# Final combine, norm and store stage reworked from sets of three tiles to a per-tile pipeline with a private buffer pair for every tile

A Trainium2 kernel in raw Bass, reviewed for correctness before it was run.

## The reference

~~~python
import jax
import jax.numpy as jnp
from jax import lax
import numpy as np
D_MODEL = 1024
BATCH = 1
SEQ = 1024
DEPTH = 2
DEC_BATCH = 8
DEC_SEQ = 8
PAST_LEN = 256
PAGE_SIZE = 128
N_A = DEPTH // 2
N_B = DEPTH - N_A
CONV_WIDTH = 3
WINDOWS = (128, 512, 2048)
DILATIONS = (1, 4, 16)
N_ATTN_GROUPS = 3
HEADS_PER_GROUP = 8
HEAD_DIM = D_MODEL // HEADS_PER_GROUP
N_KV_HEADS = HEADS_PER_GROUP
KV_WIDTH = N_KV_HEADS * HEAD_DIM
Q_WIDTH = N_ATTN_GROUPS * HEADS_PER_GROUP * HEAD_DIM
WINDOW_MAX = max(WINDOWS)
ROPE_THETA = 10000.0
MOE_GROUPS = 4
EXPERTS_PER_GROUP = 4
N_EXPERTS = MOE_GROUPS * EXPERTS_PER_GROUP
EXPERT_TOP_K = 2
D_EXPERT = D_MODEL // 2
EXPERT_BLOCK = 128
RMS_EPS = 1e-6
NEG_BIG = -1e30
kernel_name = 'yoco_shortconv_dilated_swa_hmoe_step'
def rmsnorm(x, g):
    xf = x.astype(jnp.float32)
    y = xf * lax.rsqrt(jnp.mean(xf * xf, axis=-1, keepdims=True) + RMS_EPS)
    return (y * g.astype(jnp.float32)).astype(x.dtype)
def rope(x, pos):
    half = HEAD_DIM // 2
    inv_freq = jnp.power(jnp.float32(ROPE_THETA), -jnp.arange(half, dtype=jnp.float32) / half)
    ang = pos.astype(jnp.float32)[:, None] * inv_freq[None, :]
    shape = (1, pos.shape[0]) + (1,) * (x.ndim - 3) + (half,)
    cos = jnp.cos(ang).reshape(shape)
    sin = jnp.sin(ang).reshape(shape)
    xf = x.astype(jnp.float32)
    x1, x2 = xf[..., :half], xf[..., half:]
    return jnp.concatenate([x1 * cos - x2 * sin, x2 * cos + x1 * sin], axis=-1).astype(x.dtype)
def short_conv_mixer(xn, prev, w_in, conv_k, w_out):
    s = xn.shape[1]
    c_gate, b_gate, hid = jnp.split(xn @ w_in, 3, axis=-1)
    u = c_gate * hid
    ucat = jnp.concatenate([prev.astype(u.dtype), u], axis=1)
    conv = conv_k[0] * ucat[:, 0:s]
    for i in range(1, CONV_WIDTH):
        conv = conv + conv_k[i] * ucat[:, i:i + s]
    y = (b_gate * conv) @ w_out
    return y, ucat[:, s:]
def shared_kv(h, g, w_kv, pos):
    b, s, _ = h.shape
    k, v = jnp.split(rmsnorm(h, g) @ w_kv, 2, axis=-1)
    k = rope(k.reshape(b, s, N_KV_HEADS, HEAD_DIM), pos)
    return k, v.reshape(b, s, N_KV_HEADS, HEAD_DIM)
def dilated_attention_prompt(q, k, v, dilation, window):
    b, s, h, c = q.shape
    span = window // dilation
    unit = dilation * span
    sp = -(-s // unit) * unit
    n_blk = sp // unit
    def to_blocks(t):
        t = jnp.pad(t, ((0, 0), (0, sp - s), (0, 0), (0, 0)))
        t = t.reshape(b, sp // dilation, dilation, h, c).transpose(0, 2, 1, 3, 4)
        return t.reshape(b, dilation, n_blk, span, h, c)
    def with_prev(t):
        prev = jnp.pad(t[:, :, :-1], ((0, 0), (0, 0), (1, 0), (0, 0), (0, 0), (0, 0)))
        return jnp.concatenate([prev, t], axis=3)
    qb = to_blocks(q)
    kc = with_prev(to_blocks(k))
    vc = with_prev(to_blocks(v))
    scores = jnp.einsum('brnqhc,brnkhc->brnhqk', qb, kc).astype(jnp.float32)
    qi = jnp.arange(span)[:, None] + span
    kj = jnp.arange(2 * span)[None, :]
    rel = qi - kj
    band = (rel >= 0) & (rel <= span)
    has_prev = (jnp.arange(n_blk)[:, None, None] > 0) | (kj[None] >= span)
    mask = band[None] & has_prev
    scores = jnp.where(mask[None, None, :, None], scores, NEG_BIG)
    lse = jax.nn.logsumexp(scores, axis=-1)
    p = jnp.exp(scores - lse[..., None])
    out = jnp.einsum('brnhqk,brnkhc->brnqhc', p.astype(v.dtype), vc)
    out = out.reshape(b, dilation, sp // dilation, h, c).transpose(0, 2, 1, 3, 4).reshape(b, sp, h, c)[:, :s]
    lse = lse.transpose(0, 1, 2, 4, 3).reshape(b, dilation, sp // dilation, h)
    lse = lse.transpose(0, 2, 1, 3).reshape(b, sp, h)[:, :s]
    return out, lse
def dilated_attention_sample(q, k_all, v_all, n_past, dilation, window):
    b, n, h, c = q.shape
    span = window // dilation
    idx = n_past + jnp.arange(n)[:, None] - dilation * jnp.arange(span + 1)[None, :]
    valid = idx >= 0
    flat = jnp.maximum(idx, 0).reshape(-1)
    kg = jnp.take(k_all, flat, axis=1).reshape(b, n, span + 1, h, c)
    vg = jnp.take(v_all, flat, axis=1).reshape(b, n, span + 1, h, c)
    scores = jnp.einsum('bnhc,bnjhc->bnhj', q, kg).astype(jnp.float32)
    scores = jnp.where(valid[None, :, None, :], scores, NEG_BIG)
    lse = jax.nn.logsumexp(scores, axis=-1)
    p = jnp.exp(scores - lse[..., None])
    out = jnp.einsum('bnhj,bnjhc->bnhc', p.astype(v_all.dtype), vg)
    return out, lse
def merge_by_denominator(outs, lses):
    w = jax.nn.softmax(jnp.stack(lses, axis=0), axis=0)
    return jnp.einsum('gbsh,gbshc->bshc', w.astype(outs[0].dtype), jnp.stack(outs, axis=0))
def routed_expert_ffn(t, expert, gate, w1, w3, w2):
    n_tok, d = t.shape
    n_exp = w1.shape[0]
    n_assign = expert.size
    flat_e = expert.reshape(-1)
    flat_tok = jnp.arange(n_assign, dtype=jnp.int32) // expert.shape[1]
    flat_gate = gate.reshape(-1)
    order = jnp.argsort(flat_e)
    se, stok, sgate = flat_e[order], flat_tok[order], flat_gate[order]
    counts = jax.ops.segment_sum(jnp.ones_like(flat_e), flat_e, num_segments=n_exp)
    padded = (counts + EXPERT_BLOCK - 1) // EXPERT_BLOCK * EXPERT_BLOCK
    pad_end = jnp.cumsum(padded)
    pad_start = pad_end - padded
    start = jnp.cumsum(counts) - counts
    slot = pad_start[se] + jnp.arange(n_assign, dtype=jnp.int32) - start[se]
    n_blocks = -(-(n_assign + n_exp * (EXPERT_BLOCK - 1)) // EXPERT_BLOCK)
    n_slots = n_blocks * EXPERT_BLOCK
    slot_tok = jnp.full((n_slots,), n_tok, jnp.int32).at[slot].set(stok)
    slot_gate = jnp.zeros((n_slots,), gate.dtype).at[slot].set(sgate)
    block_expert = jnp.minimum(
        jnp.searchsorted(pad_end, jnp.arange(n_blocks, dtype=jnp.int32) * EXPERT_BLOCK, side='right'),
        n_exp - 1)
    t_pad = jnp.concatenate([t, jnp.zeros((1, d), t.dtype)], axis=0)
    xs = t_pad[slot_tok].reshape(n_blocks, EXPERT_BLOCK, d)
    def expert_block(args):
        xb, e = args
        return (jax.nn.silu(xb @ w1[e]) * (xb @ w3[e])) @ w2[e]
    ys = lax.map(expert_block, (xs, block_expert)).reshape(n_slots, d)
    ys = ys * slot_gate[:, None].astype(ys.dtype)
    return jnp.zeros((n_tok + 1, d), t.dtype).at[slot_tok].add(ys)[:n_tok]
def hierarchical_moe(xn, wg, bg, we, be, w1, w3, w2):
    b, s, d = xn.shape
    t = xn.reshape(b * s, d)
    pg = jax.nn.softmax((t @ wg).astype(jnp.float32) + bg.astype(jnp.float32), axis=-1)
    gp, gi = lax.top_k(pg, 1)
    le = ((t @ we).astype(jnp.float32) + be.astype(jnp.float32)).reshape(b * s, MOE_GROUPS, EXPERTS_PER_GROUP)
    le = jnp.take_along_axis(le, gi[:, :, None], axis=1)[:, 0]
    ev, ei = lax.top_k(jax.nn.softmax(le, axis=-1), EXPERT_TOP_K)
    gate = gp * ev / jnp.sum(ev, axis=-1, keepdims=True)
    expert = gi * EXPERTS_PER_GROUP + ei
    return routed_expert_ffn(t, expert, gate, w1, w3, w2).reshape(b, s, d)
def setup_inputs(seed: int = 0) -> dict:
    key = jax.random.key(seed)
    ks = jax.random.split(key, 24)
    def nrm(k, shape, scale):
        return jax.random.normal(k, shape, jnp.float32) * scale
    w_buf = min(WINDOW_MAX, PAST_LEN)
    return {
        'x_prompt': nrm(ks[0], (BATCH, SEQ, D_MODEL), 1.0),
        'x_sample': nrm(ks[1], (DEC_BATCH, DEC_SEQ, D_MODEL), 1.0),
        'cache_k': nrm(ks[2], (DEC_BATCH, w_buf, N_KV_HEADS, HEAD_DIM), 1.0),
        'cache_v': nrm(ks[3], (DEC_BATCH, w_buf, N_KV_HEADS, HEAD_DIM), 1.0),
        'state_conv': nrm(ks[4], (N_A, DEC_BATCH, CONV_WIDTH - 1, D_MODEL), 1.0),
        'norm_mix': 1.0 + nrm(ks[5], (DEPTH, D_MODEL), 0.02),
        'norm_ffn': 1.0 + nrm(ks[6], (DEPTH, D_MODEL), 0.02),
        'norm_kv': 1.0 + nrm(ks[7], (D_MODEL,), 0.02),
        'norm_final': 1.0 + nrm(ks[8], (D_MODEL,), 0.02),
        'conv_w_in': nrm(ks[9], (N_A, D_MODEL, 3 * D_MODEL), D_MODEL ** -0.5),
        'conv_kernel': nrm(ks[10], (N_A, CONV_WIDTH, D_MODEL), CONV_WIDTH ** -0.5),
        'conv_w_out': nrm(ks[11], (N_A, D_MODEL, D_MODEL), D_MODEL ** -0.5),
        'attn_w_q': nrm(ks[12], (N_B, D_MODEL, Q_WIDTH), D_MODEL ** -0.5),
        'attn_w_kv': nrm(ks[13], (D_MODEL, 2 * KV_WIDTH), D_MODEL ** -0.5),
        'attn_w_o': nrm(ks[14], (N_B, KV_WIDTH, D_MODEL), KV_WIDTH ** -0.5),
        'router_group_w': nrm(ks[15], (DEPTH, D_MODEL, MOE_GROUPS), D_MODEL ** -0.5),
        'router_group_b': nrm(ks[16], (DEPTH, MOE_GROUPS), 0.01),
        'router_expert_w': nrm(ks[17], (DEPTH, D_MODEL, N_EXPERTS), D_MODEL ** -0.5),
        'router_expert_b': nrm(ks[18], (DEPTH, N_EXPERTS), 0.01),
        'expert_w1': nrm(ks[19], (DEPTH, N_EXPERTS, D_MODEL, D_EXPERT), D_MODEL ** -0.5),
        'expert_w3': nrm(ks[20], (DEPTH, N_EXPERTS, D_MODEL, D_EXPERT), D_MODEL ** -0.5),
        'expert_w2': nrm(ks[21], (DEPTH, N_EXPERTS, D_EXPERT, D_MODEL), D_EXPERT ** -0.5),
    }
def reference(x_prompt, x_sample, cache_k, cache_v, state_conv, norm_mix, norm_ffn, norm_kv,
              norm_final, conv_w_in, conv_kernel, conv_w_out, attn_w_q, attn_w_kv, attn_w_o,
              router_group_w, router_group_b, router_expert_w, router_expert_b,
              expert_w1, expert_w3, expert_w2):
    def forward(x, pos, conv_prev, attend):
        b, s, _ = x.shape
        h = x
        conv_states = []
        k = v = None
        for layer in range(DEPTH):
            xn = rmsnorm(h, norm_mix[layer])
            if layer < N_A:
                y, st = short_conv_mixer(xn, conv_prev[layer], conv_w_in[layer],
                                         conv_kernel[layer], conv_w_out[layer])
                conv_states.append(st)
            else:
                if layer == N_A:
                    k, v = shared_kv(h, norm_kv, attn_w_kv, pos)
                j = layer - N_A
                q = (xn @ attn_w_q[j]).reshape(b, s, N_ATTN_GROUPS, HEADS_PER_GROUP, HEAD_DIM)
                q = rope(q, pos) * (HEAD_DIM ** -0.5)
                o = attend(q, k, v)
                y = o.reshape(b, s, KV_WIDTH) @ attn_w_o[j]
            h = h + y
            h = h + hierarchical_moe(rmsnorm(h, norm_ffn[layer]), router_group_w[layer],
                                     router_group_b[layer], router_expert_w[layer],
                                     router_expert_b[layer], expert_w1[layer],
                                     expert_w3[layer], expert_w2[layer])
        return rmsnorm(h, norm_final), jnp.stack(conv_states, axis=0), k, v
    def attend_prompt(q, k, v):
        outs, lses = [], []
        for g in range(N_ATTN_GROUPS):
            o, l = dilated_attention_prompt(q[:, :, g], k, v, DILATIONS[g], WINDOWS[g])
            outs.append(o)
            lses.append(l)
        return merge_by_denominator(outs, lses)
    def attend_sample(q, k, v):
        n_past = cache_k.shape[1]
        k_all = jnp.concatenate([cache_k.astype(k.dtype), k], axis=1)
        v_all = jnp.concatenate([cache_v.astype(v.dtype), v], axis=1)
        outs, lses = [], []
        for g in range(N_ATTN_GROUPS):
            o, l = dilated_attention_sample(q[:, :, g], k_all, v_all, n_past, DILATIONS[g], WINDOWS[g])
            outs.append(o)
            lses.append(l)
        return merge_by_denominator(outs, lses)
    b_p, s_p, d_p = x_prompt.shape
    pos_p = jnp.arange(s_p, dtype=jnp.int32)
    conv_zero = jnp.zeros((N_A, b_p, CONV_WIDTH - 1, d_p), x_prompt.dtype)
    y_prompt, conv_p, k_p, v_p = forward(x_prompt, pos_p, conv_zero, attend_prompt)
    keep = min(WINDOW_MAX, s_p)
    k_p = k_p[:, s_p - keep:]
    v_p = v_p[:, s_p - keep:]
    pos_s = PAST_LEN + jnp.arange(x_sample.shape[1], dtype=jnp.int32)
    y_sample, conv_s, k_s, v_s = forward(x_sample, pos_s, state_conv, attend_sample)
    return (y_prompt, y_sample, k_p, v_p, conv_p, k_s, v_s, conv_s)
_drawn_inputs = setup_inputs
def setup_inputs(seed=0):
    import zlib
    import numpy as np
    out = dict(_drawn_inputs(seed))
    spreads = {}
    factors = {'norm_kv': 2.85, 'norm_final': 2.98, 'router_group_b': 3.779, 'router_expert_b': 3.31}
    for name, (base, spread) in spreads.items():
        noise = np.random.default_rng([zlib.crc32(name.encode()), seed]).standard_normal(out[name].shape)
        drawn = base * np.exp(spread * noise) if base else spread * noise
        out[name] = jnp.asarray(drawn.astype(out[name].dtype))
    for name, factor in factors.items():
        out[name] = (out[name] * factor).astype(out[name].dtype)
    return out
~~~

## The kernel before

This version passed the check below.

Parts that the change does not touch are left out, as marked.

~~~python
import math
from contextlib import ExitStack
import numpy as np
import concourse.bass as bass
from concourse import mybir
F32 = mybir.dt.float32
F32R = mybir.dt.float32r
I32 = mybir.dt.int32
ALU = mybir.AluOpType
ACT = mybir.ActivationFunctionType
AX = mybir.AxisListType
D = 1024
SEQ = 1024
DEC_B, DEC_S = 8, 8
NSMP = DEC_B * DEC_S
NTOK = SEQ + NSMP
P = 128
TILES = (NTOK + P - 1) // P
NPAD = TILES * P
DK = D // P
PAST = 256
WINDOW_KEYS = 128
GROUPS = 3
HEADS = 8
HD = 128
NE = 16
EG = 4
DE = 512
EPS = 1e-6
NEG = -1e30
SCALE = HD ** -0.5
CONV = 3
MBLK = (2 * NTOK + NE * (P - 1)) // P
CHUNKS = [(0, 384), (384, 384), (768, NTOK - 768)]
C2P = SEQ - 768
UW = SEQ + CONV - 1
US = DEC_S + CONV - 1
ROUTE = EG + NE
ONE = 1
def begin(eng, *sems):
    for s in sems:
        for one in s if isinstance(s, list) else [s]:
# ... lines 43 to 50 left out
class Ctx:
    def __init__(self, nc, tag=""):
        self.nc, self.stack, self.tag, self.used = nc, ExitStack(), tag, 0
    def sb(self, name, shape, dt=F32):
        self.used += math.prod(shape[1:])
        return self.stack.enter_context(self.nc.sbuf_tensor(self.tag + name, shape, dt))
    def ps(self, name, shape, dt=F32):
        return self.stack.enter_context(self.nc.psum_tensor(self.tag + name, shape, dt))
    def close(self):
        self.stack.close()
def stage_conv(nc, G, A, M, F, layer, R):
    S = G.sem
# ... lines 63 to 74 left out
    SLICE = DK * 3 * P
    raw = flat_h[:, 0:SLICE].rearrange("p (k c n) -> p k c n", k=DK, c=3)
    UB = UW + DEC_B * US
# ... lines 78 to 87 left out
    NC = len(CHUNKS)
    EARLY = (0, 1)
    LATE = (2, 3, 4, 7, 5, 6)
    POOL_LOW = (2,)
    HIGH = {k: n + 1 for n, k in enumerate(EARLY + LATE)}
    DVE_LOW = EARLY + tuple(k for k in LATE if k not in POOL_LOW)
    ORDER = list(range(TILES - 2)) + [TILES - 1, TILES - 2]
    TAIL = NTOK - P * (TILES - 1)
# ... lines 96 to 100 left out
    def weight(f):
        return first if f == 0 else raw
    def gain(k):
        return G.gcol[:, GAIN_MIX0, k:k + 1]
    def hist_view(u):
# ... lines 106 to 111 left out
    with nc.Block() as block:
        @block.sync
        def _(sp):
# ... lines 115 to 125 left out
            sp.wait_ge(tr_ok, 3)
            sp.wait_ge(sq, 3)
            load(1)
            sp.wait_ge(tr_ok, 6)
            sp.wait_ge(sq, 6)
            load_out(2, 3, 5, 8)
            for f in range(2, DK):
# ... lines 133 to 140 left out
            sp.wait_ge(last_ok, DK)
            sp.dma_start(A["o_conv"], M.last[:, :, :]).then_inc(stored, 16)
            for k in (2, 4):
                sp.wait_ge(*out_low_of(k))
# ... lines 145 to 150 left out
            for n in range(TILES - 1):
                F.store(sp, n)
            sp.wait_ge(stored, 16)
        @block.gpsimd
        def _(pool):
            pool.memset(G.ssq[:, :], 1.0).then_inc(filled, 1)
            pool.wait_ge(filled, 1)
            pool.memset(G.ones[:, :], 1.0).then_inc(filled, 1)
            pool.wait_ge(filled, 2)
            pool.wait_ge(xh_ok, TILES)
            pool.wait_ge(sq, TILES)
            pool.memset(ub[:, :, 0:CONV - 1], 0.0).then_inc(filled, 1)
            pool.wait_ge(filled, 3)
# ... lines 164 to 172 left out
        def _(pe):
# ... lines 174 to 232 left out
            KS = EARLY + LATE
# ... lines 234 to 258 left out
        def _(act):
            act.dma_start(G.ident[:, :], A["c_ident"]).then_inc(c_ready, 16)
            act.dma_start(G.gcol[:, :, :], A["gains_col"]).then_inc(c_ready, 16)
            act.dma_start(first, A["conv_w_in_t"][0]).then_inc(first_ready, 16)
            act.dma_start(G.upper[:, :], A["c_upper"]).then_inc(late, 16)
            act.dma_start(G.table[:, :], A["c_table"]).then_inc(late, 16)
# ... lines 265 to 268 left out
            def w_high(f):
# ... lines 270 to 275 left out
                for k in range(DK):
                    act.activation(flat(cwh[f % 2][:, k]), flat(weight(f)[:, k]), ACT.Copy, scale=gain(k)).then_inc(wh_ok, 1)
            def square(t):
                n = rows_of(t)
                act.wait_ge(x_ready[t], 16)
                after(act, sq, t)
                act.activation(acc[0:n, 0:D], G.h[0:n, t, :], ACT.Square, accum_out=G.ssq[0:n, t:t + 1]).then_inc(sq, 1)
            def inverse_row(n):
                act.wait_ge(bc_ok, n + 1)
# ... lines 285 to 317 left out
            inverse_row(2)
            act.activation(M.r0[:, :], M.var[:, 1, :], ACT.Sqrt).then_inc(root_ok, 1)
            for n in range(1, NC):
                gate_copy(0, n)
# ... lines 322 to 352 left out
        def _(dve):
# ... lines 354 to 364 left out
            def statistics(n):
                dve.wait_ge(sq, 3 * n + 3)
                part = slice(3 * n, 3 * n + 3)
                link(dve.tensor_scalar(M.var[:, 0, part], G.ssq[:, part], 1.0 / D, EPS, ALU.mult, ALU.add))
                link(dve.reciprocal(M.var[:, 1, part], M.var[:, 0, part]))
                for t in range(3 * n, 3 * n + 3):
                    r = rows_of(t)
                    dve.tensor_scalar(diag[0:r, t, 0:r], G.ident[0:r, 0:r], M.var[0:r, 1, t:t + 1], None, ALU.mult).then_inc(diag_ok, 1)
            def gated(f, n):
                u, m = f % 2, f * NC + n
# ... lines 375 to 419 left out
            def finish(n):
# ... lines 421 to 426 left out
                if t == TILES - 1:
# ... lines 428 to 430 left out
                    add = dve.scalar_tensor_tensor(out=row, in0=M.tail[:, :, :].rearrange("p a n -> p (a n)"), scalar=scale, in1=row,
                                                   op0=ALU.mult, op1=ALU.add)
                add.then_inc(added, 1)
            dve.wait_ge(c_ready, 32)
            for t in range(3):
# ... lines 436 to 460 left out
            z_low(2)
            dve.wait_ge(root_ok, 1)
            dve.wait_ge(again[0], 16)
            for n in range(TILES - 1):
# ... lines 465 to 483 left out
class RouteFront:
    def __init__(self, G, A, tag, layer, R, c, below, order, banks, pl):
        S = G.sem
# ... lines 487 to 500 left out
    def load(self, eng):
# ... lines 502 to 505 left out
        eng.dma_start(R.bias[:, EG:], A["router_expert_b"][layer, :].partition_broadcast(P)).then_inc(self.small_ready, 16)
        eng.dma_start(self.gain[:, :], A["norm_ffn"][layer, :].partition_broadcast(P)).then_inc(self.small_ready, 16)
    def scale(self, pool):
        pool.wait_ge(self.small_ready, 16 * 5)
        pool.tensor_tensor(self.wr[:, :, :], self.wr[:, :, :], self.gcol[:, :].unsqueeze(2).to_broadcast([P, DK, ROUTE]), ALU.mult)\
            .then_inc(self.scaled, 1)
    def store(self, sp, n):
        t = self.order[n]
        sp.wait_ge(self.rows_ok, n + 1)
        sp.dma_start(self.A["s_rows"][t * P:(t + 1) * P, :], self.rows[:, n % 2, :]).then_inc(self.stored[n % 2], 16)
    def transposes(self, pe, n, part, added):
        i = 2 * n + part
        if part == 0:
            pe.wait_ge(added, n + 1)
        after(pe, self.xt_ok, i - len(self.banks) + 1)
        bank = self.banks[i % len(self.banks)]
# ... lines 522 to 525 left out
    def logits(self, pe, n):
# ... lines 527 to 535 left out
        mm.then_inc(self.logit_ok, 1)
    def square(self, act, n, added):
        t = self.order[n]
        act.wait_ge(added, n + 1)
        after(act, self.sq, n)
        act.activation(self.junk[:, :], self.G.h[:, t, :], ACT.Square, accum_out=self.G.ssq[:, t:t + 1]).then_inc(self.sq, 1)
    def root(self, act, n):
        t = self.order[n]
        act.wait_ge(self.var_ok, n + 1)
        act.activation(self.st[:, 1, t:t + 1], self.st[:, 0, t:t + 1], ACT.Sqrt).then_inc(self.root_ok, 1)
    def copy(self, act, n, part):
        i = 2 * n + part
# ... lines 548 to 551 left out
    def copy_last(self, dve):
# ... lines 553 to 556 left out
        dve.tensor_copy(self.xt[:, n % 2, DK // 2:, :], self.banks[i % len(self.banks)][:, 0:DK // 2, :]).then_inc(self.xt_last, 1)
    def variance(self, dve, n):
        t = self.order[n]
        dve.wait_ge(self.sq, n + 1)
        dve.tensor_scalar(self.st[:, 0, t:t + 1], self.G.ssq[:, t:t + 1], 1.0 / D, EPS, ALU.mult, ALU.add).then_inc(self.var_ok, 1)
    def inverse(self, dve, n):
        t = self.order[n]
        dve.wait_ge(self.root_ok, n + 1)
        dve.reciprocal(self.st[:, 2, t:t + 1], self.st[:, 1, t:t + 1]).then_inc(self.rstd_ok, 1)
    def normed(self, dve, n):
        t = self.order[n]
        dve.wait_ge(self.rstd_ok, n + 1)
        if n == 0:
            dve.wait_ge(self.small_ready, 16 * 5)
        after(dve, self.stored[n % 2], 16 * (n // 2))
        dve.scalar_tensor_tensor(out=self.rows[:, n % 2, :], in0=self.G.h[:, t, :], scalar=self.st[:, 2, t:t + 1],
                                 in1=self.gain[:, :], op0=ALU.mult, op1=ALU.mult).then_inc(self.rows_ok, 1)
    def bias(self, dve, n):
        t = self.order[n]
        dve.wait_ge(self.logit_ok, n + 1)
        dve.wait_ge(self.rstd_ok, n + 1)
        dve.scalar_tensor_tensor(out=self.R.lg[:, t, :], in0=self.pl[:, 0:ROUTE], scalar=self.st[:, 2, t:t + 1],
                                 in1=self.R.bias[:, :], op0=ALU.mult, op1=ALU.add).then_inc(self.bias_ok, 1)
# ... lines 580 to 584 left out
def stage_route(nc, G, A, tag, layer, R, F):
    S = G.sem
# ... lines 587 to 589 left out
    T = TILES
# ... lines 591 to 618 left out
    K = G.consts
    CHUNK = 2 * T // 3
    def b4(x):
        return x.unsqueeze(2).to_broadcast([P, T, EG])
    with nc.Block() as block:
        @block.sync
        def _(sp):
# ... lines 626 to 629 left out
            for u in range(2):
                sp.wait_ge(F.stored[u], 16 * ((T + 1 - u) // 2))
        @block.scalar
        def _(act):
# ... lines 634 to 660 left out
        def _(dve):
# ... lines 662 to 715 left out
            link(dve.tensor_scalar(R.block_expert[:, :], bef[:, :], float(NE - 1), None, ALU.min))
            link(dve.tensor_scalar(R.last[:, :], ends[:, NE - 1:NE], -1.0, None, ALU.add))
            link(dve.memset(R.slot_tok[:, MBLK:], 0))
            dve.wait_ge(tok_ok, 1)
            link(dve.tensor_copy(R.slot_tok[:, 0:MBLK], pl[2][:, 0:MBLK]))
            dve.wait_ge(exp_ok, 2)
            link(dve.tensor_reduce(s, exp_t[:, 1], AX.X, ALU.add))
            link(dve.reciprocal(gp, s))
            link(dve.tensor_scalar(r, e2, 1.0, None, ALU.add))
            link(dve.reciprocal(r, r))
            tt(R.gates[:, 0], gp, r, ALU.mult)
            tt(R.gates[:, 1], R.gates[:, 0], e2, ALU.mult)
    c.close()
def stage_experts(nc, G, A, tag, layer, R):
    S = G.sem
# ... lines 731 to 733 left out
    (blank, zero_ok, passed, index_ok, gathered, xt_ps, xh_ok, xl_ok, a_ok, b_ok, silu_ok, hid_ok, hid_ps, hh_ok, hl_ok,
     y_ok, ys_ok, stored) = (S(f"{tag}_{n}") for n in (
         "blank", "zero", "passed", "index", "gathered", "x_transposed", "x_high", "x_low", "w1_product", "w3_product",
         "silu", "hidden", "hidden_transposed", "hidden_high", "hidden_low", "w2_product", "rows", "stored"))
    passed_end = S(f"{tag}_passed_end")
    c = Ctx(nc, tag + "_")
    HK = DE // P
# ... lines 741 to 757 left out
    def last_block(eng):
        return eng.value_load(R.last[0:1, 0:1], min_val=NE - 1, max_val=MBLK - 1)
    def expert_of(eng, b):
        return eng.value_load(R.block_expert[0:1, bass.ds(b, 1)], min_val=0, max_val=NE - 1)
    with nc.Block() as block:
        @block.sync
        def _(sp):
            begin(sp, blank)
            def load(m, e):
                sp.wait_ge(lo_ok[m], e + ONE)
# ... lines 768 to 775 left out
            load(2, NE - 1)
            if R.next is not None:
                for m in range(2):
                    sp.wait_ge(lo_ok[m], NE + ONE)
                    sp.dma_start(raw[m][:, :, :], A["w_v"][m]).then_inc(R.next.ready[m], 16)
            sp.wait_ge(zero_ok, 1 + ONE)
            last = last_block(sp)
            with sp.Fori(NE, MBLK) as b:
                sp.dma_start(A["s_ys"][bass.ds(b * P, P), :].rearrange("p (a d) -> p a d", d=64),
                             zero[:, :].unsqueeze(1).to_broadcast([P, D // 64, 64]), cond=(b > last)).then_inc(blank, 16)
            sp.wait_ge(blank, 16 * (MBLK - NE) + ONE)
        @block.gpsimd
        def _(pool):
            begin(pool, index_ok, xg_ok)
            bound = pool.to_reg(NPAD - 1)
            def gather(b, rows):
                pool.indirect_dma_start(out=xg[:, :], out_offset=None, in_=A["s_rows"][:, :],
                                        in_offset=bass.IndirectOffsetOnAxis(ap=rows, axis=0),
                                        bounds_check=bound).then_inc(gathered, 16)
            gather(0, R.slot_tok[:, 0:1])
            last = last_block(pool)
            pool.wait_ge(gathered, 16)
            pool.sem_inc(xg_ok, 1)
            with pool.Fori(1, MBLK + 1) as b:
                with pool.If(b <= last + 1):
                    pool.tensor_copy(idx[:, :], R.slot_tok[:, bass.ds(b, 1)]).then_inc(index_ok, 1)
# ... lines 802 to 808 left out
        def _(pe):
            begin(pe, xt_ps, a_ok, b_ok, hid_ps, y_ok)
            def product(out, lh, ll, m, k0, k1, cols):
                terms = [(k, a, b) for k in range(k0, k1) for a, b in ((lh, wh), (lh, wl), (ll, wh))]
# ... lines 813 to 849 left out
            last = last_block(pe)
            with pe.Fori(1, MBLK) as b:
                with pe.If(b <= last):
                    e = expert_of(pe, b)
# ... lines 854 to 862 left out
        def _(act):
            begin(act, hi_ok[2], silu_ok, hh_ok, xh_ok, ys_ok, stored)
            def high(m, e, used, count):
                act.wait_ge(raw_ready[m], e * 16 + 16 + ONE)
# ... lines 867 to 878 left out
            def hidden_high(b):
                act.wait_ge(hid_ps, b + 1 + ONE)
                act.wait_ge(y_ok, b + ONE)
                act.activation(hh[:, :, :], ph[:, :, :], ACT.Copy).then_inc(hh_ok, 1)
            def rows(b):
                act.wait_ge(y_ok, b + 1 + ONE)
                act.wait_ge(stored, b * 16 + ONE)
                act.activation(ys[:, :], py[:, :, :].rearrange("p a n -> p (a n)"), ACT.Copy).then_inc(ys_ok, 1)
                act.wait_ge(ys_ok, b + 1 + ONE)
                act.dma_start(A["s_ys"][bass.ds(b * P, P), :], ys[:, :]).then_inc(stored, 16)
            x_high(0)
            high(2, 0, raw_ready[2], 16)
# ... lines 891 to 894 left out
            with act.If(e_next > 0):
                high(0, e_next, a_ok, 1)
                high(1, e_next, b_ok, 1)
            with act.Fori(1, MBLK) as b:
                with act.If(b <= last):
                    before, e, after = (expert_of(act, b + n) for n in (-1, 0, 1))
# ... lines 901 to 905 left out
                    with act.If(after > e):
                        high(1, after, b_ok, b + 1)
                    rows(b - 1)
                    with act.If(e > before):
                        high(2, e, y_ok, b)
            hidden_high(last)
            if R.next is None:
                rows(last)
            else:
                def next_high(half):
# ... lines 916 to 921 left out
                next_high(0)
                rows(last)
                next_high(1)
            act.wait_ge(stored, last * 16 + 16 + ONE)
            act.sem_inc(passed_end, 1)
        @block.vector
        def _(dve):
            begin(dve, lo_ok[2], xl_ok, hid_ok, hl_ok, zero_ok)
            dve.memset(zero[:, :], 0.0).then_inc(zero_ok, 1)
            def low(m, e):
# ... lines 932 to 936 left out
            def hidden(b):
                dve.wait_ge(b_ok, b + 1 + ONE)
                dve.wait_ge(silu_ok, b + 1 + ONE)
                dve.tensor_tensor(hid[:, :], pb[:, :], hid[:, :], ALU.mult).then_inc(hid_ok, 1)
            def x_low(b):
                dve.wait_ge(xh_ok, b + 1 + ONE)
                dve.tensor_tensor(xl[:, :, :], tp[:, :, :], xh[:, :, :].bitcast(F32), ALU.subtract).then_inc(xl_ok, 1)
            def hidden_low(b):
                dve.wait_ge(hh_ok, b + 1 + ONE)
                dve.tensor_tensor(hl[:, :, :], ph[:, :, :], hh[:, :, :].bitcast(F32), ALU.subtract).then_inc(hl_ok, 1)
            low(0, 0)
            x_low(0)
            low(1, 0)
            low(2, 0)
            last = last_block(dve)
            hidden(0)
            x_low(1)
            e_next = expert_of(dve, 1)
            with dve.If(e_next > 0):
                low(0, e_next)
                low(1, e_next)
            with dve.Fori(1, MBLK) as b:
                with dve.If(b <= last):
                    before, e, after = (expert_of(dve, b + n) for n in (-1, 0, 1))
                    hidden_low(b - 1)
                    with dve.If(after > e):
                        low(0, after)
                    hidden(b)
                    x_low(b + 1)
                    with dve.If(after > e):
                        low(1, after)
                    with dve.If(e > before):
                        low(2, e)
            hidden_low(last)
            if R.next is not None:
                for n in range(2 * DK):
                    half, k = divmod(n, DK)
                    dve.wait_ge(R.next.high_ok, n + 1)
                    dve.scalar_tensor_tensor(out=R.next.low[:, half, k], in0=raw[half][:, k], scalar=G.gcol[:, GAIN_KV, k:k + 1],
                                             in1=R.next.high[:, half, k].bitcast(F32), op0=ALU.mult, op1=ALU.subtract)\
                        .then_inc(R.next.low_ok, 1)
                dve.wait_ge(R.next.low_ok, 2 * DK)
    c.close()
def stage_combine_out(nc, G, A, tag, R):
    S = G.sem
    got = [S(f"{tag}_gathered{u}") for u in range(3)]
    stored = [S(f"{tag}_stored{u}") for u in range(3)]
    first, done, sq, var_ok, root_ok, rstd_ok, out_ok, g_ready = (S(f"{tag}_{n}") for n in (
        "first", "added", "squares", "var", "root", "rstd", "out", "gain"))
    c = Ctx(nc, tag + "_")
    y = [[c.sb(f"y{u}{k}", [P, D]) for k in range(2)] for u in range(3)]
    junk = c.sb("junk", [P, 2, D])
    st = c.sb("stats", [P, 3, TILES])
    g = c.sb("gain", [P, D])
    rows = c.sb("rows", [P, 3, D])
    SETS = TILES // 3
    def rows_of(t):
        return P if t < TILES - 1 else NTOK - P * (TILES - 1)
    with nc.Block() as block:
        @block.gpsimd
        def _(pool):
            for t in range(TILES):
                if t >= 3:
                    pool.wait_ge(done, t - 2 + ONE)
                for k in range(2):
                    pool.indirect_dma_start(out=y[t % 3][k][0:rows_of(t), :], out_offset=None, in_=A["s_ys"][:, :],
                                            in_offset=bass.IndirectOffsetOnAxis(ap=R.slot[0:rows_of(t), k, t:t + 1], axis=0),
                                            bounds_check=MBLK * P - 1).then_inc(got[t % 3], 16)
        @block.sync
        def _(sp):
            begin(sp, g_ready, stored)
            sp.dma_start(g[:, :], A["norm_final"].partition_broadcast(P)).then_inc(g_ready, 16)
            for t in range(TILES):
                n = rows_of(t)
                sp.wait_ge(out_ok, t + 1 + ONE)
                sp.dma_start(A["o_y"][t * P:t * P + n, :], rows[0:n, t % 3, :]).then_inc(stored[t % 3], 16)
            for u in range(3):
                sp.wait_ge(stored[u], 16 * SETS + ONE)
        @block.scalar
        def _(act):
            begin(act, sq, root_ok)
            for t in range(TILES):
                act.wait_ge(done, t + 1 + ONE)
                if t >= 2:
                    act.wait_ge(sq, t - 1 + ONE)
                act.activation(junk[:, t % 2, :], G.h[:, t, :], ACT.Square, accum_out=G.ssq[:, t:t + 1]).then_inc(sq, 1)
                if t % 3 == 2:
                    i = t // 3
                    act.wait_ge(var_ok, i + 1 + ONE)
                    act.activation(st[:, 1, t - 2:t + 1], st[:, 0, t - 2:t + 1], ACT.Sqrt).then_inc(root_ok, 1)
        @block.vector
        def _(dve):
            begin(dve, first, done, var_ok, rstd_ok, out_ok)
            def norm(i):
                dve.wait_ge(root_ok, i + 1 + ONE)
                dve.reciprocal(st[:, 2, i * 3:i * 3 + 3], st[:, 1, i * 3:i * 3 + 3]).then_inc(rstd_ok, 1)
                dve.wait_ge(rstd_ok, i + 1 + ONE)
                for u in range(3):
                    t = i * 3 + u
                    if i >= 1:
                        dve.wait_ge(stored[u], i * 16 + ONE)
                    dve.scalar_tensor_tensor(out=rows[:, u, :], in0=G.h[:, t, :], scalar=st[:, 2, t:t + 1], in1=g[:, :],
                                             op0=ALU.mult, op1=ALU.mult).then_inc(out_ok, 1)
            for i in range(SETS):
                for u in range(3):
                    t = i * 3 + u
                    n = rows_of(t)
                    dve.wait_ge(got[u], 32 * (i + 1))
                    for k, s in ((0, first), (1, done)):
                        dve.scalar_tensor_tensor(out=G.h[0:n, t, :], in0=y[u][k][0:n, :], scalar=R.gates[0:n, k, t:t + 1],
                                                 in1=G.h[0:n, t, :], op0=ALU.mult, op1=ALU.add).then_inc(s, 1)
                        dve.wait_ge(s, t + 1 + ONE)
                if i == 0:
                    dve.wait_ge(g_ready, 16 + ONE)
                else:
                    norm(i - 1)
                dve.wait_ge(sq, i * 3 + 3 + ONE)
                dve.tensor_scalar(st[:, 0, i * 3:i * 3 + 3], G.ssq[:, i * 3:i * 3 + 3], 1.0 / D, EPS,
                                  ALU.mult, ALU.add).then_inc(var_ok, 1)
            norm(SETS - 1)
    c.close()
def router(nc, G, layer):
    R = Ctx(nc, f"moe{layer}_")
    R.gates = R.sb("gates", [P, 2, TILES])
    R.slot = R.sb("slot", [P, 2, TILES], I32)
    R.slot_tok = R.sb("slot_tok", [P, MBLK + 2], I32)
    R.block_expert = R.sb("block_expert", [P, MBLK + 1], I32)
    R.last = R.sb("last", [P, 1], I32)
    R.lg, R.bias, R.st = G.lg, G.bias, G.st
    return R
def layer_moe(nc, G, A, layer, R, F):
    X = Ctx(nc, f"raw{layer}_")
    R.raw = [X.sb("w1", [P, DK, DE]), X.sb("w3", [P, DK, DE]), X.sb("w2", [P, DE // P, D])]
    R.wh, R.wl = ([X.sb(f"{part}_{m}", [P, DK, DE], F32R) for m in ("w1", "w3")] for part in ("high", "low"))
    R.size = X.used
    R.hi_ok, R.lo_ok = ([G.sem(f"moe{layer}_{m}_{part}") for m in ("w1", "w3")] for part in ("high", "low"))
    R.raw_ready = [G.sem(f"raw{layer}_ready{m}") for m in range(3)]
    R.next = None
    if layer == 0:
        R.next = Ctx(nc, "wv_")
        R.next.ready, R.next.high_ok, R.next.low_ok = ([G.sem(f"wv_ready{n}") for n in range(2)], G.sem("wv_high"), G.sem("wv_low"))
    stage_route(nc, G, A, f"r{layer}", layer, R, F)
    if layer == 0:
        value_weights(nc, R, X)
    stage_experts(nc, G, A, f"e{layer}", layer, R)
    X.close()
def value_weights(nc, R, X):
    X.close()
    R.next.low = R.next.sb("low", [P, 2, DK, VH], F32R)
    R.next.high = R.next.sb("high", [P, 2, DK, VH], F32R)
    R.next.close()
    X.sb("room", [P, 2 * DK * DE + DE // P * D + 4 * DK * DE])
def after(eng, sem, n):
    if n > 0:
        eng.wait_ge(sem, n)
VH = HEADS // 2 * HD
SMP_ROWS = P
NEWK = NSMP
SMP_KEYS = PAST + NEWK
SLOTS = 1 + GROUPS
K_SLOT, Q_SLOT = 0, 1
QT = SEQ // P
PAIRS = 4
NSLOT = HEADS * SLOTS
def idle_transposes(pe, G, out, n):
    for _ in range(n):
        pe.transpose(out, G.ident[:, :], G.ident[:, :])
class WeightRing:
    def __init__(self, G, raw, c):
        S = G.sem
# ... lines 1107 to 1119 left out
    def scale(self, pool, G, q):
        g = G.gcol[:, GAIN_KV if q % SLOTS == K_SLOT else GAIN_MIX1, :].unsqueeze(2).to_broadcast([P, DK, P])
        pool.wait_ge(self.ready[q % 2], 16 * (q // 2 + 1))
        pool.tensor_tensor(self.raw[:, q % 2], self.raw[:, q % 2], g, ALU.mult).then_inc(self.scaled, 1)
    def low(self, pool, q, to=None, high=None):
        pool.wait_ge(self.high_ok, q + 1)
        to = self.wl[:, q % 2] if to is None else to
        high = self.wh[:, q % 2] if high is None else high
        pool.tensor_tensor(to, self.raw[:, q % 2], high.bitcast(F32), ALU.subtract).then_inc(self.low_ok, 1)
def stage_values(nc, G, A, R, xh, xl, y, ring):
    S = G.sem
    got = [S(f"va_gathered{u}") for u in range(2)]
    stored = [S(f"va_stored{u}") for u in range(2)]
    (first, done, sq, var_ok, root_ok, rstd_ok, rows_ok, tr_ok, high_ok, low_ok, kept, prod, out_ok, warm) = (
        S("va_" + n) for n in ("first", "added", "squares", "var", "root", "rstd", "rows", "transposed", "high", "low", "kept",
                               "product", "out", "warm"))
    c = Ctx(nc, "va_")
    wvh, wvl = R.next.high, R.next.low
    st = c.sb("stats", [P, 3, TILES])
    vst = c.sb("vst", [P, 2, VH])
    tp = [c.ps(f"tp{u}", [P, DK, P]) for u in range(2)]
    pv = [c.ps(f"pv{u}", [P, VH]) for u in range(4)]
    HALF = DK // 2
# ... lines 1143 to 1152 left out
    with nc.Block() as block:
        @block.sync
        def _(sp):
            def keep(t):
                sp.wait_ge(done, t + 1)
                sp.dma_start(A["s_h"][t * P:(t + 1) * P, :], G.h[:, t, :]).then_inc(kept, 16)
            def store(i):
                t, half = divmod(i, 2)
                n = rows_of(t)
                sp.wait_ge(out_ok, i + 1)
                sp.dma_start(A["o_v"][t * P:t * P + n, half * HEADS // 2:(half + 1) * HEADS // 2, :].rearrange("t h c -> t (h c)"),
                             vst[0:n, i % 2]).then_inc(stored[i % 2], 16)
            keep(0)
            keep(1)
# ... lines 1167 to 1174 left out
            for u in range(2):
                sp.wait_ge(stored[u], 16 * TILES)
        @block.gpsimd
        def _(pool):
            for t in range(TILES):
                after(pool, tr_ok, t - 1)
                after(pool, sq, t - 1)
                n = rows_of(t)
                for k in range(2):
                    pool.indirect_dma_start(out=y[0:n, t % 2, k, :], out_offset=None, in_=A["s_ys"][:, :],
                                            in_offset=bass.IndirectOffsetOnAxis(ap=R.slot[0:n, k, t:t + 1], axis=0),
                                            bounds_check=MBLK * P - 1).then_inc(got[t % 2], 16)
            for q in range(2):
                ring.scale(pool, G, q)
# ... lines 1189 to 1191 left out
        def _(act):
            def square(t):
                act.wait_ge(done, t + 1)
                act.activation(y[:, t % 2, 1, :], G.h[:, t, :], ACT.Square, accum_out=G.ssq[:, t:t + 1]).then_inc(sq, 1)
            def root(t):
                act.wait_ge(var_ok, t + 1)
                act.activation(st[:, 1, t:t + 1], st[:, 0, t:t + 1], ACT.Sqrt).then_inc(root_ok, 1)
            def x_high(t):
                for n, ks in enumerate(part_slices(t)):
                    act.wait_ge(tr_ok, t + 1) if t else act.wait_ge(tr_ok, 1) if n else act.wait_ge(warm, 2)
                    act.activation(xh[:, ks, cols(t)], tp[t % 2][:, ks, 0:rows_of(t)], ACT.Copy).then_inc(high_ok, 1)
            def evict(i):
                act.wait_ge(prod, i + 1)
                after(act, stored[i % 2], 16 * (i // 2))
                n = rows_of(i // 2)
                act.activation(vst[0:n, i % 2], pv[i % 4][0:n, :], ACT.Copy).then_inc(out_ok, 1)
            act.wait_ge(warm, 1)
            act.activation(st[:, 1, 0:1], st[:, 2, 0:1], ACT.Sqrt)
            for t in range(TILES):
                square(t)
                root(t)
                if t >= 2:
                    evict(2 * t - 4)
# ... lines 1215 to 1223 left out
        def _(dve):
            dve.memset(st[:, 2, 0:1], 1.0).then_inc(warm, 1)
            def add(t):
                n = rows_of(t)
                dve.wait_ge(got[t % 2], 32 * (t // 2 + 1))
                for k, s in ((0, first), (1, done)):
                    dve.scalar_tensor_tensor(out=G.h[0:n, t, :], in0=y[0:n, t % 2, k, :], scalar=R.gates[0:n, k, t:t + 1],
                                             in1=G.h[0:n, t, :], op0=ALU.mult, op1=ALU.add).then_inc(s, 1)
                    dve.wait_ge(s, t + 1)
# ... lines 1233 to 1236 left out
            def normed(t):
                dve.wait_ge(sq, t + 1)
                dve.tensor_scalar(st[:, 0, t:t + 1], G.ssq[:, t:t + 1], 1.0 / D, EPS, ALU.mult, ALU.add).then_inc(var_ok, 1)
                dve.wait_ge(root_ok, t + 1)
                dve.reciprocal(st[:, 2, t:t + 1], st[:, 1, t:t + 1]).then_inc(rstd_ok, 1)
                dve.wait_ge(rstd_ok, t + 1)
                dve.tensor_scalar(y[:, t % 2, 0, :], G.h[:, t, :], st[:, 2, t:t + 1], None, ALU.mult).then_inc(rows_ok, 1)
            for t in range(TILES):
                add(t)
# ... lines 1246 to 1252 left out
        def _(pe):
# ... lines 1254 to 1262 left out
            def values(i):
                t, half = divmod(i, 2)
                after(pe, out_ok, i - 3)
                rows, out = cols(t), pv[i % 4][0:rows_of(t), :]
                for k in range(DK):
                    if half == 0 and k % HALF == 0:
                        pe.wait_ge(low_ok, parts_until(t) - parts(t) + (1 if k < HALF else parts(t)))
                    pe.matmul(out, xh[:, k, rows], wvh[:, half, k, :], start=(k == 0), stop=False)
                    pe.matmul(out, xl[:, k, rows], wvh[:, half, k, :], start=False, stop=False)
                    mm = pe.matmul(out, xh[:, k, rows], wvl[:, half, k, :], start=False, stop=(k == DK - 1))
                mm.then_inc(prod, 1)
            idle_transposes(pe, G, pv[0][:, 0:P], 80)
# ... lines 1275 to 1303 left out
def stage_heads(nc, G, A, xh, xl, H, ring):
    S = G.sem
    c = H.c
    NC = len(CHUNKS)
    TL = group_tiles()
    NT = len(TL)
    NSTEP = NT + 2
    NBATCH = NT // PAIRS + 1
    PARTS = ((0, 1, 2), (3, 4, 5), (6, 7))
    WIN = SLOTS * NC * len(PARTS)
    NEWQ = DEC_S * GROUPS
# ... lines 1315 to 1348 left out
    with nc.Block() as block:
# ... lines 1350 to 1574 left out
        def _(dve):
            dve.wait_ge(table_ready, 16 * 2)
            HALF = HD // 2
# ... lines 1578 to 1637 left out
def stage_merge(nc, G, A, H, layer, R):
    S = G.sem
# ... lines 1640 to 1644 left out
    TAIL = NTOK - P * (TILES - 1)
    ORDER = list(range(TILES - 2)) + [TILES - 1, TILES - 2]
# ... lines 1647 to 1661 left out
    F = RouteFront(G, A, "mf", layer, R, over, c.used, ORDER, [c.ps("th", [P, DK // 2, P])], c.ps("pl", [P, 512]))
    def rows_of(t):
        return P if t < TILES - 1 else NTOK - P * (TILES - 1)
    with nc.Block() as block:
# ... lines 1666 to 1697 left out
        def _(dve):
# ... lines 1699 to 1720 left out
            def merge(m):
                u, n = m % 2, rows_of(ORDER[m])
                dve.wait_ge(weight_ok, m + 1)
                for g, before, done in ((1, first_ok, second_ok), (2, second_ok, rows_ok)):
                    for half in range(2):
                        dve.wait_ge(before, 2 * m + half + 1)
                        for k in range(half * HEADS // 2, (half + 1) * HEADS // 2):
                            add = dve.scalar_tensor_tensor(out=orow[0:n, u, k, :], in0=og[0:n, u, g, k, 0:HD], scalar=ex[0:n, u, g, k:k + 1],
                                                           in1=orow[0:n, u, k, :], op0=ALU.mult, op1=ALU.add)
                        add.then_inc(done, 1)
            def low_part(m):
                t = ORDER[m]
# ... lines 1733 to 1736 left out
            def finish(m):
# ... lines 1738 to 1746 left out
                if t == TILES - 1:
# ... lines 1748 to 1750 left out
                    add = dve.tensor_tensor(row, tail[:, :, :].rearrange("p a n -> p (a n)"), row, ALU.add)
                add.then_inc(added, 1)
            maxima(0)
            weights(0)
# ... lines 1755 to 1874 left out
def layer_attention(nc, G, A, R, R1):
    H = Ctx(nc, "la_")
    WEIGHTS = 2 * 2 * DK * VH
# ... lines 1878 to 1915 left out
    F = stage_merge(nc, G, A, H, 1, R1)
    H.close()
    return F
def build(nc, A):
    G = Ctx(nc)
    sems = []
    def new_sem(name):
        sems.append(nc.alloc_semaphore(name))
# ... lines 1924 to 1940 left out
    R = [router(nc, G, layer) for layer in range(2)]
    F = layer_conv(nc, G, A, R[0])
    layer_moe(nc, G, A, 0, R[0], F)
    clear_sems()
    F = layer_attention(nc, G, A, R[0], R[1])
# ... lines 1946 to 1951 left out
class Consts:
    def __init__(self, table):
# ... lines 1954 to 1958 left out
        T = TILES
# ... lines 1960 to 1965 left out
def layer_conv(nc, G, A, R):
    c = Ctx(nc, "lc_")
    M = Ctx(nc, "po_")
# ... lines 1969 to 1985 left out
    F = RouteFront(G, A, "pof", 0, R, M, DK * NPAD, list(range(TILES - 2)) + [TILES - 1, TILES - 2], None, None)
# ... lines 1987 to 2008 left out
TABLE_COLS = P + 2 * TILES + EG + NE * TILES
N_GAINS = 3
# ... lines 2011 to 2014 left out
def _constants(np):
# ... lines 2016 to 2018 left out
    pos = np.concatenate([np.arange(SEQ), PAST + np.tile(np.arange(DEC_S), DEC_B)]).astype(f)
# ... lines 2020 to 2040 left out
    return {
        "c_ident": np.eye(P, dtype=f),
        "c_upper": -(np.arange(P)[:, None] >= np.arange(P)[None, :]).astype(f),
        "c_table": np.concatenate([np.tile(np.arange(P), (P, 1)), tok, np.tile(np.arange(EG, 0, -1), (P, 1)),
                                   np.tile(np.maximum(np.arange(TILES) * P, 1) - (np.arange(TILES) == 0) * 2, (P, 1)),
                                   np.tile(np.tile(np.arange(TILES) > 0, NE), (P, 1))], axis=1).astype(f),
# ... lines 2047 to 2053 left out
_OUTS = {
    "o_y": (NTOK, D), "o_kT": (HEADS, HD, NTOK), "o_v": (NTOK, HEADS, HD), "o_conv": (P, DK, (CONV - 1) * (1 + DEC_B)),
}
_PLAIN = ["x_prompt", "x_sample", "conv_w_out", "attn_w_o", "expert_w1", "expert_w3", "expert_w2",
          "norm_final", "norm_ffn", "router_group_b", "router_expert_b"]
def kernel(**inputs):
# ... lines 2060 to 2083 left out
    A = {}
    for name, a in arrays.items():
        A[name] = nc.dram_tensor("in_" + name, a.shape, _mybir.dt.from_np(a.dtype), kind="ExternalInput").ap()
    for name, shape in _OUTS.items():
        A[name] = nc.dram_tensor("out_" + name, shape, _mybir.dt.float32, kind="ExternalOutput").ap()
    A["s_rows"] = nc.dram_tensor("s_rows", (NPAD, D), _mybir.dt.float32).ap()
    A["s_h"] = nc.dram_tensor("s_h", (NPAD, D), _mybir.dt.float32).ap()
    A["s_ys"] = nc.dram_tensor("s_ys", (MBLK * P, D), _mybir.dt.float32).ap()
    A["s_og"] = nc.dram_tensor("s_og", (GROUPS, SEQ, HEADS, HD + 2), _mybir.dt.float32).ap()
    A["s_os"] = nc.dram_tensor("s_os", (2, P, HEADS, HD + 2), _mybir.dt.float32).ap()
# ... lines 2094 to 2105 left out
~~~

## The change

The last stage gathers each token's two expert rows, adds them to the residual, applies the final RMS norm and stores the output. The rewrite gives all nine tiles their own pair of gather buffers, so GpSimd can issue all eighteen gathers at once instead of waiting for a slot. Statistics and norm then run tile by tile, with variance one tile and norm two tiles behind the add. The normed rows overwrite the tile's first gather buffer, which removes the separate `rows` buffer and its store waits.

~~~diff
--- before.py
+++ after.py
@@ -978,83 +978,73 @@
                 dve.wait_ge(R.next.low_ok, 2 * DK)
     c.close()
 def stage_combine_out(nc, G, A, tag, R):
     S = G.sem
-    got = [S(f"{tag}_gathered{u}") for u in range(3)]
-    stored = [S(f"{tag}_stored{u}") for u in range(3)]
-    first, done, sq, var_ok, root_ok, rstd_ok, out_ok, g_ready = (S(f"{tag}_{n}") for n in (
-        "first", "added", "squares", "var", "root", "rstd", "out", "gain"))
+    got = [S(f"{tag}_gathered{t}") for t in range(TILES)]
+    first, done, sq, var_ok, root_ok, rstd_ok, out_ok, g_ready, stored = (S(f"{tag}_{n}") for n in (
+        "first", "added", "squares", "var", "root", "rstd", "out", "gain", "stored"))
     c = Ctx(nc, tag + "_")
-    y = [[c.sb(f"y{u}{k}", [P, D]) for k in range(2)] for u in range(3)]
+    y = [[c.sb(f"y{t}{k}", [P, D]) for k in range(2)] for t in range(TILES)]
     junk = c.sb("junk", [P, 2, D])
     st = c.sb("stats", [P, 3, TILES])
     g = c.sb("gain", [P, D])
-    rows = c.sb("rows", [P, 3, D])
-    SETS = TILES // 3
     def rows_of(t):
         return P if t < TILES - 1 else NTOK - P * (TILES - 1)
     with nc.Block() as block:
         @block.gpsimd
         def _(pool):
             for t in range(TILES):
-                if t >= 3:
-                    pool.wait_ge(done, t - 2 + ONE)
                 for k in range(2):
-                    pool.indirect_dma_start(out=y[t % 3][k][0:rows_of(t), :], out_offset=None, in_=A["s_ys"][:, :],
+                    pool.indirect_dma_start(out=y[t][k][0:rows_of(t), :], out_offset=None, in_=A["s_ys"][:, :],
                                             in_offset=bass.IndirectOffsetOnAxis(ap=R.slot[0:rows_of(t), k, t:t + 1], axis=0),
-                                            bounds_check=MBLK * P - 1).then_inc(got[t % 3], 16)
+                                            bounds_check=MBLK * P - 1).then_inc(got[t], 16)
         @block.sync
         def _(sp):
-            begin(sp, g_ready, stored)
             sp.dma_start(g[:, :], A["norm_final"].partition_broadcast(P)).then_inc(g_ready, 16)
             for t in range(TILES):
                 n = rows_of(t)
-                sp.wait_ge(out_ok, t + 1 + ONE)
-                sp.dma_start(A["o_y"][t * P:t * P + n, :], rows[0:n, t % 3, :]).then_inc(stored[t % 3], 16)
-            for u in range(3):
-                sp.wait_ge(stored[u], 16 * SETS + ONE)
+                sp.wait_ge(out_ok, t + 1)
+                sp.dma_start(A["o_y"][t * P:t * P + n, :], y[t][0][0:n, :]).then_inc(stored, 16)
+            sp.wait_ge(stored, 16 * TILES)
         @block.scalar
         def _(act):
-            begin(act, sq, root_ok)
             for t in range(TILES):
-                act.wait_ge(done, t + 1 + ONE)
-                if t >= 2:
-                    act.wait_ge(sq, t - 1 + ONE)
+                act.wait_ge(done, t + 1)
+                after(act, sq, t - 1)
                 act.activation(junk[:, t % 2, :], G.h[:, t, :], ACT.Square, accum_out=G.ssq[:, t:t + 1]).then_inc(sq, 1)
-                if t % 3 == 2:
-                    i = t // 3
-                    act.wait_ge(var_ok, i + 1 + ONE)
-                    act.activation(st[:, 1, t - 2:t + 1], st[:, 0, t - 2:t + 1], ACT.Sqrt).then_inc(root_ok, 1)
+                act.wait_ge(var_ok, t + 1)
+                act.activation(st[:, 1, t:t + 1], st[:, 0, t:t + 1], ACT.Sqrt).then_inc(root_ok, 1)
         @block.vector
         def _(dve):
-            begin(dve, first, done, var_ok, rstd_ok, out_ok)
-            def norm(i):
-                dve.wait_ge(root_ok, i + 1 + ONE)
-                dve.reciprocal(st[:, 2, i * 3:i * 3 + 3], st[:, 1, i * 3:i * 3 + 3]).then_inc(rstd_ok, 1)
-                dve.wait_ge(rstd_ok, i + 1 + ONE)
-                for u in range(3):
-                    t = i * 3 + u
-                    if i >= 1:
-                        dve.wait_ge(stored[u], i * 16 + ONE)
-                    dve.scalar_tensor_tensor(out=rows[:, u, :], in0=G.h[:, t, :], scalar=st[:, 2, t:t + 1], in1=g[:, :],
-                                             op0=ALU.mult, op1=ALU.mult).then_inc(out_ok, 1)
-            for i in range(SETS):
-                for u in range(3):
-                    t = i * 3 + u
-                    n = rows_of(t)
-                    dve.wait_ge(got[u], 32 * (i + 1))
-                    for k, s in ((0, first), (1, done)):
-                        dve.scalar_tensor_tensor(out=G.h[0:n, t, :], in0=y[u][k][0:n, :], scalar=R.gates[0:n, k, t:t + 1],
-                                                 in1=G.h[0:n, t, :], op0=ALU.mult, op1=ALU.add).then_inc(s, 1)
-                        dve.wait_ge(s, t + 1 + ONE)
-                if i == 0:
-                    dve.wait_ge(g_ready, 16 + ONE)
-                else:
-                    norm(i - 1)
-                dve.wait_ge(sq, i * 3 + 3 + ONE)
-                dve.tensor_scalar(st[:, 0, i * 3:i * 3 + 3], G.ssq[:, i * 3:i * 3 + 3], 1.0 / D, EPS,
-                                  ALU.mult, ALU.add).then_inc(var_ok, 1)
-            norm(SETS - 1)
+            def add(t):
+                n = rows_of(t)
+                dve.wait_ge(got[t], 32)
+                for k, s in ((0, first), (1, done)):
+                    dve.scalar_tensor_tensor(out=G.h[0:n, t, :], in0=y[t][k][0:n, :], scalar=R.gates[0:n, k, t:t + 1],
+                                             in1=G.h[0:n, t, :], op0=ALU.mult, op1=ALU.add).then_inc(s, 1)
+                    if k == 0:
+                        dve.wait_ge(first, t + 1)
+            def variance(t):
+                dve.wait_ge(sq, t + 1)
+                dve.tensor_scalar(st[:, 0, t:t + 1], G.ssq[:, t:t + 1], 1.0 / D, EPS, ALU.mult, ALU.add).then_inc(var_ok, 1)
+            def norm(t):
+                n = rows_of(t)
+                dve.wait_ge(root_ok, t + 1)
+                dve.reciprocal(st[:, 2, t:t + 1], st[:, 1, t:t + 1]).then_inc(rstd_ok, 1)
+                dve.wait_ge(rstd_ok, t + 1)
+                if t == 0:
+                    dve.wait_ge(g_ready, 16)
+                dve.scalar_tensor_tensor(out=y[t][0][0:n, :], in0=G.h[0:n, t, :], scalar=st[0:n, 2, t:t + 1], in1=g[0:n, :],
+                                         op0=ALU.mult, op1=ALU.mult).then_inc(out_ok, 1)
+            for t in range(TILES):
+                add(t)
+                if t >= 1:
+                    variance(t - 1)
+                if t >= 2:
+                    norm(t - 2)
+            norm(TILES - 2)
+            variance(TILES - 1)
+            norm(TILES - 1)
     c.close()
 def router(nc, G, layer):
     R = Ctx(nc, f"moe{layer}_")
     R.gates = R.sb("gates", [P, 2, TILES])
~~~

## The check

The check is the build for the chip, then a run in the instruction-level simulator with its race detector on. The run must end, and the outputs must be finite and agree with the reference within bounds. The ways it can end:

A. it passes
B. a data race: two accesses to the same memory (SBUF, PSUM or DRAM) that nothing orders, a PSUM bank conflict among them
C. a semaphore race: a wait that different increments can meet, or an increment or clear that is not ordered with a wait and can change what the wait sees
D. deadlock or hang: instructions wait on each other for ever, whether the build finds the cycle, the simulator stops, or the run times out
E. NaN or inf turns up in an output or on the way
F. wrong values: finite, but they differ from the reference by more than the check allows
G. a read of memory that was never written or still holds another tile's data, or an access out of bounds
H. the build refuses the kernel: no space, an operand or instruction that the hardware rules do not allow, or a check of the builder such as low-precision accumulation
I. the chip stops the program with an error

## The review, before the run

Sizes: `NTOK` = 1088, so `TILES` = 9 and the last tile has 64 rows.

**Gather buffers.** Each `y[t][k]` is written by one gather. `got[t]` collects 16 + 16, and `dve.wait_ge(got[t], 32)` needs both. No buffer takes a second gather, so dropping the `done` wait on GpSimd is sound.

**Reuse of `y[t][0]` for the output.** Before `norm(t)` writes it, its accesses are the gather (covered by `got[t]`) and the k=0 add. DVE passes `dve.wait_ge(first, t + 1)` after that add. The store reads the buffer after `sp.wait_ge(out_ok, t + 1)`, and nothing writes it later.

**`G.h`.** The k=1 add reads what k=0 wrote, and the wait on `first` stands between them. DVE no longer waits on `done`, so the suspicion is `norm(t)` reading `G.h` too early. The order goes through ScalarE: `done` t+1, square, `sq` t+1, `variance(t)`, `var_ok` t+1, Sqrt, `root_ok` t+1, then `norm(t)`. The next add touches another tile.

**Statistics.** `G.ssq` and each row of `st` are used by single column t. The writes and reads are ordered by `sq`, `var_ok`, `root_ok` and `rstd_ok`. `RouteFront` and `stage_values` use the same column pattern.

**`junk`.** Square t reuses half t%2 from square t-2. `after(act, sq, t - 1)` waits until t-1 squares are complete, which includes t-2.

**Counts.** `begin` and `ONE` are gone from every wait in the stage together, with no leftover offset. `first`, `done`, `sq`, `var_ok`, `root_ok`, `rstd_ok` and `out_ok` each get nine increments, each kind from one engine in program order. `stored` gets 9 × 16 = 144 and is awaited only at 144, so no subset of stores can satisfy it. `g_ready` is awaited at 16 before the first read of `g`.

**Deadlock.**
- DVE runs add 0; add 1, var 0; add 2, var 1, norm 0; and so on to add 8, var 7, norm 6; then norm 7, var 8, norm 8.
- ScalarE at tile t blocks on `var_ok` t+1. `variance(t)` needs only `sq` t+1, which ScalarE has already produced.
- `norm(7)` needs `root_ok` 8, which follows `variance(7)` in the last loop trip.
- `variance(8)` needs square 8, which needs add 8 and Sqrt 7, both available. `norm(8)` follows. There is no cycle.

**Tail tile.** The gathers, adds, norm and store all use 0:64. Rows 64 to 127 of `y[8]` are never written and never read. Square still reads all 128 rows of `G.h[:, 8, :]`, as the passing version did.

**Earlier stage's memory.** The larger `y` covers more of what `stage_experts` used. That stage waits for its stores, blanks, weight loads and gathers. The first gathers, the `g` load and ScalarE's scratch writes already relied on the block boundary before this change.

**Space.** `y` is 18 × 4 = 72 KiB per partition. With `junk` at 8 and `g` at 4 the stage needs about 84 KiB. `G.h` adds 36 KiB and the constants a little. The Trainium skill's SBUF page gives about 208 KiB usable. `layer_moe` held 112 KiB of weights in X alone and has closed it, so this fits.

**Builder rules.** The nine semaphore names match nine strings, and tensor names y00 to y81 are unique. All DVE operands start at partition 0. Nothing here uses PSUM.

**Numerics.** The operations and their order per row are unchanged.

**Gather queue.** Eighteen gathers of at most 128 rows are outstanding, against six before. That is about 2,300 row descriptors per side over sixteen engines, which is modest for a 16 KiB per partition descriptor area.

**Least trusted place.** The semaphore budget grows from 14 to 18 here (`got` +6, `stored` -2). The allocator and most of `stage_heads` are not shown, and the Trainium skill's overview gives 256 per core. `clear_sems()` between the layers suggests the budget is managed, and four more is a small step.

Chances: A 92%, B 2%, C 1%, D 1%, E 0.5%, F 1%, G 0.5%, H 2%, I 0%.

Forecast: A

## The result

The version passed the check. It also gave the right result on a Trainium2 chip.

## Which parts matter

Each of these was run through the same check:

- the change without its part at lines 982 to 987 (from `got = [S(f"{tag}_gathered{u}") for u in range(3)]`) of the kernel before: was refused by the build ("IndexError: list index out of range /   line 2085, in kernel: build(nc, A) /   line 1938, in build: stage_combine_out(nc, G, A, "c1", R[1])")
- the change without its part at lines 999 to 1007 (from `if t >= 3:`) of the kernel before: failed with a semaphore race ("SemaphoreRace: DVE (I-16755) waits for semaphore $238 c1_gain >= 16, which can be met part-way through SP (I-16666) (incremented it to 1), SP (I-16668) (incremented it to 17): on hardware the wait may pass before all of it has landed.")

## Why

The stage holds because three changes were made together: private buffers and semaphores per tile, counts that start at zero, and a DVE order that never waits ahead of its own increments.

**Counts.** The two runs with a part left out bear on the declarations and the counts. Without lines 982 to 987, `got` and `y` keep three entries while `y[t][k]` and `got[t]` are indexed up to tile 8. The build stops with "list index out of range".

Leaving out lines 999 to 1007 keeps `begin(sp, g_ready, stored)`. The tool then reports `c1_gain` raised to 1 and afterwards to 17, while the new wait is `dve.wait_ge(g_ready, 16)`. A count that begins at 1 lets 16 be reached before the last part of the `g` load has landed. In the full change every `begin` and every `ONE` of the stage goes, so 16 is again the whole load.

That second run also kept the `done` throttle, `y[t % 3]` and `got[t % 3]`, but it says nothing about them. The `g_ready` wait is in `norm(0)`, called in trip t = 2. The wait on `got[3]`, which nothing would raise, comes in trip t = 3. That hang was not run.

**Gathers.** Each `got[t]` receives 16 twice and is awaited once, at 32, which is its total. Keeping `got[t % 3]` with the `done` throttle removed would let tile 3's increments help fill tile 0's 32 (not run).

**Output in the gather buffer.** `norm(t)` overwrites `y[t][0]`. The k = 0 add that reads it is closed by `dve.wait_ge(first, t + 1)`, the store waits at `sp.wait_ge(out_ok, t + 1)`, and no later gather targets that buffer. With three recycled pairs, a gather would also have to wait for the store (not run). All stores share `stored`, which is safe because its only wait is for 16 × 9 = 144.

**`G.h` and statistics.** DVE no longer waits on `done`. Between the k = 1 add and the norm stand ScalarE's `act.wait_ge(done, t + 1)`, then `sq`, `var_ok`, and DVE's `dve.wait_ge(root_ok, t + 1)`. Every column of `st` and `G.ssq` belongs to one tile. `after(act, sq, t - 1)` protects the two halves of `junk`; ScalarE's wait on `var_ok` in the trip before already implies it, since `variance(t - 1)` waits for `sq` at t.

**Deadlock.** On DVE, `variance(t)` always precedes `norm(t)`, at the end too: `norm(TILES - 2)`, `variance(TILES - 1)`, `norm(TILES - 1)`. If `norm(t)` came first, DVE would stop at `root_ok` before raising `var_ok`, for which ScalarE's Sqrt waits (not run).

**Not settled.** No run isolates the `first` wait, the lag of two tiles, the shared `stored` or the `junk` guard. Those rest on the printed lines and on the pass as a whole. The allocators are not printed, so the pass shows that space and semaphores suffice, but not by what margin.

## On a chip

The version also gave the right result on a Trainium2 chip, so at this size nothing the simulator left open showed up there. One matter that no printed run isolates is the GpSimd queue now holding up to eighteen gathers: the Trainium skill's "Debugging Trainium Hangs" page names too many descriptors on that queue as a cause of hangs. That page gives the descriptor area as 16 KiB per partition; no limit counted in gathers and no margin is shown.

## The review in hindsight

The forecast was right. The deciding steps were closing the `G.h` read through ScalarE, walking DVE's order to the last three calls, and checking each DMA wait against its semaphore's total.

The second left-out run shows why the line "`begin` and `ONE` are gone from every wait in the stage together, with no leftover offset" matters: with `begin(sp, g_ready, stored)` left in place, the tool reports a semaphore race on `g_ready`. That point got only a short line, while the semaphore budget was named the least trusted place, which no run above isolates. The printed waits show why the offset matters: an extra 1 on `g_ready` turns `wait_ge(g_ready, 16)` into a wait that a partial load can meet.

One number is slightly high. Eight tiles of 128 rows and one of 64, twice each, make 2,176 row descriptors per side, not about 2,300. The conclusion does not change.

## What to carry to other kernels

When a change removes a starting offset from semaphores, check that every increment of the offset and every wait that allows for it go together. A leftover 1 under a DMA wait of 16 can let the wait pass before the transfer has fully landed. Where DMAs share a semaphore while in flight, check that no wait is set below their full total, since an intermediate count does not tell which bytes have landed. Where a throttle on buffer reuse is dropped, check that the buffers were made private to each trip, and the DMA semaphores too where a wait is set below their full total.
